# A change to a kernel

A Trainium2 kernel in Tile. Each change is traced through the code before it is run; then its result is given, and at the end why.

## The inputs

From the reference program:

~~~python
D_MODEL = 1024
BATCH = 1
SEQ = 256
DEPTH = 1
DEC_BATCH = 1
DEC_SEQ = 2048
PAST_LEN = 128
GLA_HEADS = 4
GLA_WIDTH = D_MODEL // 2
GLA_DV = GLA_WIDTH // GLA_HEADS
GLA_DK = GLA_DV // 2
GLA_KWIDTH = GLA_HEADS * GLA_DK
GLA_GATE_RANK = 16
GLA_GATE_TAU = 16.0
GLA_CHUNK = 64
SGU_HEADS = 4
SGU_WIDTH = D_MODEL // 4
SGU_HEAD_DIM = SGU_WIDTH // SGU_HEADS
SGU_CHUNK = 128
POOL_WINDOWS = (2, 4, 8, 16)
POOL_GROUPS = len(POOL_WINDOWS)
POOL_WIDTH = D_MODEL // 4
POOL_GROUP_DIM = POOL_WIDTH // POOL_GROUPS
MIX_WIDTH = GLA_WIDTH + SGU_WIDTH + POOL_WIDTH
D_FF = ((8 * D_MODEL // 3 + 127) // 128) * 128
EPS = 1e-6
IN_PARTS = (GLA_KWIDTH, GLA_KWIDTH, GLA_WIDTH, GLA_WIDTH, 2 * GLA_GATE_RANK,
            SGU_WIDTH, SGU_WIDTH, POOL_WIDTH)
IN_WIDTH = sum(IN_PARTS)
IN_SPLITS = tuple(int(s) for s in np.cumsum(IN_PARTS)[:-1])
kernel_name = "hybrid_gla_sgu_pool_encoder"
_first_inputs = setup_inputs
_narrow_inputs = setup_inputs
~~~

The reference program's inputs, by name, type and shape:

~~~text
x_prompt: float32 [1, 256, 1024]
x_sample: float32 [1, 2048, 1024]
norm1_g: float32 [1, 1024]
w_in: float32 [1, 1024, 2336]
gla_gate_w2: float32 [1, 2, 16, 256]
gla_gate_b: float32 [1, 2, 256]
gla_norm_g: float32 [1, 512]
sgu_ln_g: float32 [1, 256]
sgu_ln_b: float32 [1, 256]
sgu_w: float32 [1, 4, 128, 128]
sgu_b: float32 [1, 4, 128]
pool_w: float32 [1, 4, 64, 64]
pool_scale: float32 [1, 256]
w_o: float32 [1, 1024, 1024]
norm2_g: float32 [1, 1024]
w_ffn_in: float32 [1, 1024, 5632]
conv_w: float32 [1, 3, 2816]
conv_b: float32 [1, 2816]
w_ffn_out: float32 [1, 2816, 1024]
norm_f: float32 [1024]
~~~

## The kernel

This version passes the check below. Parts that the changes do not touch are left out, as marked.

~~~python
import heapq
from contextlib import ExitStack
import numpy as np
import concourse.bass as bass
import concourse.tile as tile
from concourse import mybir
from concourse._compat import with_exitstack
F32 = mybir.dt.float32
F32R = mybir.dt.float32r
U8 = mybir.dt.uint8
AF = mybir.ActivationFunctionType
ALU = mybir.AluOpType
PSUM = bass.MemoryType.PSUM
DRAM = bass.MemoryType.DRAM
P = 128
D = 1024
KD = D // P
S_SAMPLE = 2048
S_PROMPT = 256
T = S_SAMPLE + S_PROMPT
NT = T // P
DFF = 2816
NJ = DFF // P
EPS = 1e-6
W1C = 1312
W2C = 1024
NRAW = 4
G1 = (0, 512, 896, 1312)
PARTS = (5, 5, 4, 4, 4)
CW = 388
C_ID = 0
C_TF = 128
C_TB = 256
C_MF = 384
C_MB = 512
C_CI = 640
C_IW = 642
C_EL = 644
C_ER = 660
C_N = 676
V_G1 = 0
V_SO = 8
V_G2 = 16
V_NF = 24
V_SB = 32
V_CW = 36
V_CB = V_CW + 3 * NJ
V_N = V_CB + NJ
BLOCKS = [
# ... lines 50 to 53 left out
SUPERS = [(12, 4), (8, 4), (16, 2), (4, 4), (0, 4)]
class Pipe:
    def __init__(self):
        self.pos, self.n, self.heap = 0, 0, []
    def add(self, gen, delay=0):
        self.n += 1
        heapq.heappush(self.heap, (self.pos + delay, self.n, gen))
# ... lines 61 to 67 left out
    def tick(self):
        self.pos += 1
        while self.heap and self.heap[0][0] <= self.pos:
            self.step()
    def flush(self):
        while self.heap:
            self.step()
@with_exitstack
def trunk(ctx: ExitStack, tc: tile.TileContext, xT, wa, wb, gw2, gb, rows, wsT, plw, wo, w1, w2, vec, cst, yT):
    nc = tc.nc
    V, SC, GP, TE, SY = nc.vector, nc.scalar, nc.gpsimd, nc.tensor, nc.sync
    const = ctx.enter_context(tc.tile_pool(name="const", bufs=1))
    rawp = ctx.enter_context(tc.tile_pool(name="rawp", bufs=NRAW, side="right"))
    psp = ctx.enter_context(tc.tile_pool(name="psp", bufs=1, space=PSUM))
    dr = ctx.enter_context(tc.tile_pool(name="dr", bufs=1, space=DRAM))
    ctx.enter_context(tc.manual_schedule(engines={mybir.EngineType.PE}))
    def ps(name):
        return psp.tile([P, 512], F32, tag="ps", name=name, bufs=5)
    def pmt(name):
        return psp.tile([P, 512], F32, tag="pm", name=name, bufs=3)
    def rawt(name):
        return rawp.tile([P, 1024], F32, tag="raw", name=name)
    d_q = [dr.tile([P, 512], F32, name=f"dq{i}") for i in range(NT)]
    d_o = [dr.tile([P, 512], F32, name=f"do{i}") for i in range(NT)]
    d_e = [dr.tile([P, 512], F32, name=f"de{i}") for i in range(NT)]
    d_c = [dr.tile([P, 2, 2, P], F32, name=f"dc{i}") for i in range(NT)]
    d_w = [dr.tile([P, KD, P], F32, name=f"dw{c}") for c in range(KD)]
    d_x = {s: dr.tile([P, KD, n * P], F32, name=f"dx{s}") for s, n in SUPERS}
    cs = const.tile([P, C_N], F32, name="cs")
    vc = const.tile([P, V_N], F32, name="vc")
    ident = cs[:, C_ID:C_ID + P]
    tri = const.tile([P, 2, P], F32R, name="tri")
    msk = const.tile([P, 2, P], U8, name="msk")
    ones = const.tile([P, P], F32, name="ones")
    V.memset(ones, 1.0)
    mhalf = const.tile([P, 8], F32, name="mhalf")
    V.memset(mhalf, -0.5)
    rr = const.tile([P, NT], F32, name="rr")
    rh = const.tile([P, NT], F32, name="rh")
    cc = const.tile([P, NT, 4], F32, name="cc")
    def split(hi, lo, src, scale=None):
        if scale is None:
            SC.activation(hi, src, AF.Copy)
            V.tensor_tensor(out=lo, in0=src, in1=hi.bitcast(F32), op=ALU.subtract)
        else:
            SC.activation(hi, src, AF.Copy, scale=scale)
            V.scalar_tensor_tensor(out=lo, in0=src, scalar=scale, in1=hi.bitcast(F32),
                                   op0=ALU.mult, op1=ALU.subtract)
    def mm3(out, lh, ll, rhs_h, rhs_l, first, last):
        TE.matmul(out, lh, rhs_h, start=first, stop=False)
        TE.matmul(out, lh, rhs_l, start=False, stop=False)
        TE.matmul(out, ll, rhs_h, start=False, stop=last)
    h4 = lambda t_: t_.rearrange("p (h d) -> p h d", h=4)
    v4 = lambda t_: t_.rearrange("p (h e d) -> p h e d", h=4, e=2)
    pipe = Pipe()
    SC.preload_act_table_set("natural_log_exp_and_others")
    pre = {}
    with ExitStack() as st:
        wp = st.enter_context(tc.tile_pool(name="s1w", bufs=1))
        sp = st.enter_context(tc.tile_pool(name="s1", bufs=2))
        wh = [wp.tile([P, 2, W1C], F32R, name=f"wk{k}") for k in range(KD)]
        XW = 16 + P
        PAD = 8
        xs, post = {}, {}
        def load1(i):
            xt = sp.tile([P, KD, P], F32, tag="xt", name="xt")
            SY.dma_start(out=xt, in_=xT[i])
            xs[i] = [xt]
        def prep1(i):
            xt = xs[i][0]
            xh = sp.tile([P, KD, P], F32R, tag="xh", name="xh")
            xl = sp.tile([P, KD, P], F32R, tag="xl", name="xl")
            split(xh, xl, xt)
            sq = sp.tile([P, KD, P], F32, tag="sq", name="sq", bufs=1)
            SC.activation(sq, xt, AF.Square)
            GP.tensor_tensor(out=sq[:, 0:4], in0=sq[:, 0:4], in1=sq[:, 4:8], op=ALU.add)
            GP.tensor_tensor(out=sq[:, 0:2], in0=sq[:, 0:2], in1=sq[:, 2:4], op=ALU.add)
            GP.tensor_tensor(out=sq[:, 0], in0=sq[:, 0], in1=sq[:, 1], op=ALU.add)
            xs[i] = (xh, xl, sq)
# ... lines 147 to 164 left out
        for r in range(3):
            SY.dma_start(out=zr[32 * r:32 * r + 32, 0:512], in_=gw2)
        SY.dma_start(out=zr[96:98, 0:512], in_=gb)
        zw = wp.tile([98, 512], F32R, name="zw")
        SC.activation(zw, zr[:, 0:512], AF.Copy)
        V.tensor_tensor(out=zw[32:64], in0=zr[32:64, 0:512], in1=zw[32:64].bitcast(F32), op=ALU.subtract)
        zl = sp.tile([98, 512], F32R, tag="qd", name="zl")
        V.tensor_tensor(out=zl[96:98], in0=zr[96:98, 0:512], in1=zw[96:98].bitcast(F32), op=ALU.subtract)
        SY.dma_start(out=zw[97:98].bitcast(F32), in_=zl[97:98].bitcast(F32))
        pw = wp.tile([P, 2, P], F32, name="pw")
        SY.dma_start(out=pw, in_=plw)
        NZ = 2
        af = [wp.tile([P, 512], F32, name=f"af{i}") for i in range(NZ)]
        ab = [wp.tile([P, 512], F32, name=f"ab{i}") for i in range(NZ)]
        for t_ in af + ab:
            GP.memset(t_, 0.0)
        lrs = [wp.tile([98, P], F32R, name=f"lrs{i}") for i in range(NZ)]
        for t_ in lrs:
            GP.memset(t_[96:98].bitcast(F32), 1.0)
        def stat1(i):
            pss = ps("pss")
            TE.matmul(pss[:, 0:1], xs[i][2][:, 0], ones[:, 0:1], start=True, stop=True)
            ms = sp.tile([P, 1], F32, tag="ms", name="ms")
            V.tensor_scalar(out=ms, in0=pss[:, 0:1], scalar1=1.0 / D, scalar2=EPS, op0=ALU.mult, op1=ALU.add)
            GP.tensor_tensor(out=rr[:, i:i + 1], in0=ms, in1=mhalf[:, 0:1], op=ALU.pow)
            GP.tensor_scalar(out=rh[:, i:i + 1], in0=rr[:, i:i + 1], scalar1=0.5, scalar2=None, op0=ALU.mult)
        def main1(i):
            xh, xl, _ = xs[i]
            p1 = sp.tile([P, W1C], F32, tag="p1", name="p1")
            pm = [pmt(f"pm{g}") for g in range(3)]
            def mm(k, g):
                c0, c1 = G1[g], G1[g + 1]
                mm3(pm[g][:, 0:c1 - c0], xh[:, k], xl[:, k], wh[k][:, 0, c0:c1], wh[k][:, 1, c0:c1], k == 0, k == KD - 1)
                pipe.tick()
            def evac(g):
                c0, c1 = G1[g], G1[g + 1]
                SC.activation(p1[:, c0:c1], pm[g][:, 0:c1 - c0], AF.Copy, scale=rr[:, i:i + 1])
            if i in (0, NT - 1):
                for k in range(KD):
                    for g in (2, 0, 1):
                        mm(k, g)
                    if k == 4:
                        stat1(i)
                for g in (2, 0, 1):
                    evac(g)
                pipe.add(post1(i, p1), 2)
            else:
                for g in (2, 0, 1):
                    for k in range(KD):
                        mm(k, g)
                        if g == 2 and k == 2:
                            stat1(i)
                    evac(g)
                    if g == 2:
                        pipe.add(post1(i, p1), 3)
            return p1
        state = {}
        def post1(i, p1):
# ... lines 223 to 227 left out
            lr3 = sp.tile([P, 3, 32], F32, tag="lr3", name="lr3", bufs=1)
# ... lines 229 to 236 left out
            xp = sp.tile([P, 2, 2 * PAD + P], F32, tag="xp", name="xp", bufs=3)
# ... lines 238 to 241 left out
            e1 = sp.tile([P, 512], F32, tag="e1", name="e1", bufs=1)
# ... lines 243 to 245 left out
            la = sp.tile([P, 512], F32, tag="la", name="la", bufs=1)
            V.scalar_tensor_tensor(out=la, in0=pz, scalar=0.0, in1=e1, op0=ALU.min, op1=ALU.subtract)
            lah = sp.tile([P, 512], F32R, tag="lah", name="lah", bufs=1)
            lal = sp.tile([P, 512], F32R, tag="lal", name="lal", bufs=1)
# ... lines 250 to 271 left out
            qd = sp.tile([P, 512], F32, tag="qd", name="qd")
            kd = sp.tile([P, 512], F32, tag="kd", name="kd")
            SC.activation(qd, pg, AF.Exp)
            SC.activation(kd, pg, AF.Exp, scale=-1.0)
            ee = sp.tile([P, 4, 2], F32, tag="ee", name="ee")
# ... lines 277 to 290 left out
            qT = sp.tile([P, 512], F32, tag="qT", name="qT")
            kT = sp.tile([P, 512], F32, tag="kT", name="kT", bufs=1)
# ... lines 293 to 299 left out
            if not last_of:
                nx = sp.tile([P, 512], F32, tag="sx", name="sx")
# ... lines 302 to 320 left out
            at = sp.tile([P, 512], F32, tag="at", name="at", bufs=1)
# ... lines 322 to 326 left out
            os_ = sp.tile([P, 512], F32, tag="os", name="os", bufs=1)
            SC.activation(os_, po, AF.Copy)
            GP.dma_start(out=d_o[i], in_=os_)
        def pool_tile(i, xp, first, last):
            W = 2 * PAD + P
            s2 = sp.tile([P, 2, W], F32, tag="s2", name="s2", bufs=1)
            s4 = sp.tile([P, 2, W], F32, tag="s4", name="s4", bufs=1)
            s8 = sp.tile([P, W], F32, tag="s8", name="s8", bufs=1)
            s16 = sp.tile([P, W], F32, tag="s16", name="s16", bufs=1)
# ... lines 336 to 339 left out
            dd = sp.tile([P, 2, P], F32, tag="dd", name="dd", bufs=1)
# ... lines 341 to 350 left out
            co = sp.tile([P, 2, 2, P], F32R, tag="co", name="co", bufs=1)
# ... lines 352 to 366 left out
        for i in range(NT):
# ... lines 368 to 375 left out
                pre[k] = rawt("rawb")
                SY.dma_start(out=pre[k], in_=wb[k])
            main1(i)
            if i == NT - 1:
                pipe.flush()
    with ExitStack() as st:
        wp = st.enter_context(tc.tile_pool(name="s2w", bufs=1, reuse_waits="tile"))
        sp = st.enter_context(tc.tile_pool(name="s2", bufs=2, reuse_waits="tile"))
        wh = [wp.tile([P, 2, W2C], F32R, name=f"vk{k}") for k in range(KD)]
        ws = wp.tile([P, 4, P], F32, name="ws")
        rw = wp.tile([P, 512], F32, name="rw")
        xs, ld = {}, {}
        def load2(i):
            xt = sp.tile([P, KD, P], F32, tag="xt", name="xt2", bufs=1)
            SY.dma_start(out=xt, in_=xT[i])
            first_of, last_of = i in (0, 16), i in (15, 17)
            sl = sp.tile([P, 512], F32, tag="sl", name="sl", bufs=3)
            if last_of:
                GP.memset(sl[64:128], 0.0)
            else:
                SY.dma_start(out=sl[64:128], in_=d_e[i][64:128])
            if first_of:
                GP.memset(sl[0:64], 0.0)
            else:
                SY.dma_start(out=sl[0:64], in_=d_e[i - 1][0:64])
            qT = sp.tile([P, 512], F32, tag="qT", name="qT2")
            SY.dma_start(out=qT, in_=d_q[i])
            oi = sp.tile([P, 512], F32, tag="oi", name="oi")
            SY.dma_start(out=oi, in_=d_o[i])
            xh = sp.tile([P, KD, P], F32R, tag="xh", name="xh2")
            xl = sp.tile([P, KD, P], F32R, tag="xl", name="xl2")
            split(xh, xl, xt)
            if not last_of:
                pv_ = ld[i + 1][0]
                for h in range(4):
                    V.scalar_tensor_tensor(out=sl[64:128, h * P:(h + 1) * P], in0=pv_[64:128, h * P:(h + 1) * P],
                                           scalar=cc[64:128, i, h:h + 1], in1=sl[64:128, h * P:(h + 1) * P],
                                           op0=ALU.mult, op1=ALU.add)
            xs[i] = (xh, xl)
            ld[i] = (sl, qT, oi)
        def gla2(i, box):
            sl, qT, oi = ld[i]
            po = ps("po2")
            for h in range(4):
                TE.matmul(po[:, h * P:(h + 1) * P], qT[:, h * P:(h + 1) * P], sl[:, h * P:(h + 1) * P], start=True, stop=True)
            V.tensor_tensor(out=oi, in0=po, in1=oi, op=ALU.add)
            sq = sp.tile([P, 512], F32, tag="sq", name="sq2", bufs=1)
            SC.activation(sq, oi, AF.Square)
            so = sp.tile([P, 4], F32, tag="so", name="so")
            V.tensor_reduce(out=so, in_=h4(sq), axis=mybir.AxisListType.X, op=ALU.add)
            V.tensor_scalar(out=so, in0=so, scalar1=1.0 / P, scalar2=EPS, op0=ALU.mult, op1=ALU.add)
            GP.tensor_tensor(out=so, in0=so, in1=mhalf[:, 0:4], op=ALU.pow)
            V.tensor_scalar(out=so, in0=so, scalar1=rh[:, i:i + 1], scalar2=None, op0=ALU.mult)
            box["so"] = so
            return
            yield 0
        def sgu2(i, pm, mh, ml, t0):
            uv = sp.tile([P, 512], F32, tag="uv", name="uv")
            SC.activation(uv, pm, AF.Gelu_apprx_tanh, scale=rr[:, i:i + 1])
            bs = sp.tile([P, 8], F32, tag="bs", name="bs")
            V.bn_stats(out=bs[:, 0:6], in_=uv[:, 256:512])
            mv = sp.tile([P, 2], F32, tag="mv", name="mv")
            V.bn_aggr(out=mv, in_=bs[:, 0:6])
            V.tensor_scalar(out=mv[:, 1:2], in0=mv[:, 1:2], scalar1=EPS, scalar2=None, op0=ALU.add)
            GP.tensor_tensor(out=mv[:, 1:2], in0=mv[:, 1:2], in1=mhalf[:, 0:1], op=ALU.pow)
            vn = sp.tile([P, 256], F32, tag="vn", name="vn")
            V.tensor_scalar(out=vn, in0=uv[:, 256:512], scalar1=mv[:, 0:1], scalar2=mv[:, 1:2],
                            op0=ALU.subtract, op1=ALU.mult)
            V.tensor_tensor(out=vn, in0=vn, in1=rw[:, 0:256], op=ALU.mult)
            V.tensor_tensor(out=vn, in0=vn, in1=rw[:, 256:512], op=ALU.add)
            yield 8
            pb = ps("pb")
            for h in range(4):
                TE.matmul(pb[:, h * 64:(h + 1) * 64], ws[:, h], vn[:, h * 64:(h + 1) * 64], start=True, stop=True)
            for h in range(4):
                V.scalar_tensor_tensor(out=uv[:, h * 64:(h + 1) * 64], in0=pb[:, h * 64:(h + 1) * 64],
                                       scalar=vc[:, V_SB + h:V_SB + h + 1], in1=uv[:, h * 64:(h + 1) * 64],
                                       op0=ALU.add, op1=ALU.mult)
            yield 4
            pt = ps("ptu")
            for b in range(2):
                TE.transpose(pt[:, b * P:(b + 1) * P], uv[:, b * P:(b + 1) * P], ident)
            split(mh[:, 4:6, t0:t0 + P], ml[:, 4:6, t0:t0 + P], pt[:, 0:256].rearrange("p (b t) -> p b t", t=P))
        def gate2(i, pm, box, mh, ml, t0):
            oi, so = ld[i][2], box["so"]
            th = sp.tile([P, 512], F32, tag="th", name="th")
            SC.activation(th, pm, AF.Tanh, scale=rh[:, i:i + 1])
            V.scalar_tensor_tensor(out=th, in0=th, scalar=1.0, in1=pm, op0=ALU.add, op1=ALU.mult)
            for h in range(4):
                V.scalar_tensor_tensor(out=th[:, h * P:(h + 1) * P], in0=oi[:, h * P:(h + 1) * P],
                                       scalar=so[:, h:h + 1], in1=th[:, h * P:(h + 1) * P], op0=ALU.mult, op1=ALU.mult)
            yield 6
            pt = ps("ptg")
            for b in range(4):
                TE.transpose(pt[:, b * P:(b + 1) * P], th[:, b * P:(b + 1) * P], ident)
            split(mh[:, 0:4, t0:t0 + P], ml[:, 0:4, t0:t0 + P], pt.rearrange("p (b t) -> p b t", t=P))
        def main2(i, first, mh, ml, t0):
            SY.dma_start(out=mh[:, 6:8, t0:t0 + P].bitcast(F32), in_=d_c[i][:, 0])
            SY.dma_start(out=ml[:, 6:8, t0:t0 + P].bitcast(F32), in_=d_c[i][:, 1])
            xh, xl = xs[i]
            box = {}
            pipe.add(gla2(i, box), 2)
            pm = [pmt(f"qm{g}") for g in range(2)]
            def mm(k, g):
                mm3(pm[g], xh[:, k], xl[:, k], wh[k][:, 0, g * 512:(g + 1) * 512], wh[k][:, 1, g * 512:(g + 1) * 512],
                    k == 0, k == KD - 1)
                pipe.tick()
            if first:
                for k in range(KD):
                    for g in (1, 0):
                        mm(k, g)
                pipe.add(sgu2(i, pm[1], mh, ml, t0))
            else:
                for k in range(KD):
                    mm(k, 1)
                pipe.add(sgu2(i, pm[1], mh, ml, t0))
                for k in range(KD):
                    mm(k, 0)
            pipe.add(gate2(i, pm[0], box, mh, ml, t0))
        def wo_load(c):
            raw = rawt("rawp")
            rv = raw.rearrange("p (k n) -> p k n", k=KD)
            SY.dma_start(out=rv, in_=d_w[c])
            oh = sp.tile([P, KD, P], F32R, tag="oh", name="oh")
            ol = sp.tile([P, KD, P], F32R, tag="ol", name="ol")
            split(oh, ol, rv)
            return oh, ol
        def xr_load(s, m, c):
            xr = sp.tile([P, 4, P], F32, tag="xr", name="xr")
            SY.dma_start(out=xr[:, 0:m], in_=xT[s:s + m, :, c].rearrange("i p t -> p i t"))
            return xr
        def out2(s, m, mh, ml):
            n = m * P
            nxt = wo_load(0), xr_load(s, m, 0)
            for c in range(KD):
                (oh, ol), xr = nxt
                if c + 1 < KD:
                    nxt = wo_load(c + 1), xr_load(s, m, c + 1)
                pw_ = pmt("pw")
                for k in range(KD):
                    mm3(pw_[:, 0:n], oh[:, k], ol[:, k], mh[:, k, 0:n], ml[:, k, 0:n], k == 0, k == KD - 1)
                xf = xr.rearrange("p a t -> p (a t)")[:, 0:n]
                V.tensor_tensor(out=xf, in0=pw_[:, 0:n], in1=xf, op=ALU.add)
                GP.dma_start(out=d_x[s][:, c], in_=xf)
        seq = [(s, m, i) for s, m in SUPERS for i in reversed(range(s, s + m))]
        load2(seq[0][2])
        for k in range(KD):
            if k not in pre:
# ... lines 524 to 528 left out
        due = None
        for n, (s, m, i) in enumerate(seq):
            if i == s + m - 1:
                mh = sp.tile([P, KD, 512], F32R, tag="mh", name="mh", bufs=1)
                ml = sp.tile([P, KD, 512], F32R, tag="ml", name="ml", bufs=1)
            if n + 1 < len(seq):
                load2(seq[n + 1][2])
            main2(i, n == 0, mh, ml, (i - s) * P)
            if due is not None:
                out2(*due)
                due = None
            if i == s:
                due = (s, m, mh, ml)
        pipe.flush()
        out2(*due)
    with ExitStack() as st:
        xp_ = st.enter_context(tc.tile_pool(name="fx", bufs=1, reuse_waits="tile"))
        up_ = st.enter_context(tc.tile_pool(name="fu", bufs=1, reuse_waits="tile"))
        sp = st.enter_context(tc.tile_pool(name="fs", bufs=2, reuse_waits="tile"))
        def rsq(x2, off, n):
            acc = None
            for k in range(KD):
                s = sp.tile([P, CW], F32, tag="tm", name="nsq")
                SC.activation(s[:, 0:n], x2[:, k, off:off + n], AF.Square)
                if acc is None:
                    acc = s
                    s = sp.tile([P, CW], F32, tag="nac", name="nac", bufs=1)
                    first = acc
                    acc = s
                elif first is not None:
                    GP.tensor_tensor(out=acc[:, 0:n], in0=first[:, 0:n], in1=s[:, 0:n], op=ALU.add)
                    first = None
                else:
                    GP.tensor_tensor(out=acc[:, 0:n], in0=acc[:, 0:n], in1=s[:, 0:n], op=ALU.add)
            yield
            starts = list(range(0, n - P + 1, P))
            if n % P:
                starts.append(n - P)
            pn = ps("pn")
            nb = len(starts)
            for b, c0 in enumerate(starts):
                TE.matmul(pn[:, b:b + 1], acc[:, c0:c0 + P], ones[:, 0:1], start=True, stop=True)
            r = sp.tile([P, 4], F32, tag="rt", name="rt")
            V.tensor_scalar(out=r[:, 0:nb], in0=pn[:, 0:nb], scalar1=1.0 / D, scalar2=EPS, op0=ALU.mult, op1=ALU.add)
            GP.tensor_tensor(out=r[:, 0:nb], in0=r[:, 0:nb], in1=mhalf[:, 0:nb], op=ALU.pow)
            dg = sp.tile([P, CW], F32, tag="dg", name="dg", bufs=1)
            for b, c0 in enumerate(starts):
                w = min(P, n - b * P)
                V.tensor_scalar(out=dg[:, b * P:b * P + w], in0=ident[:, P - w:P], scalar1=r[:, b:b + 1], scalar2=None, op0=ALU.mult)
            yield
            pr = ps("pr")
            TE.matmul(pr[:, 0:n], ones, dg[:, 0:n], start=True, stop=True)
            yield pr
        def run(g):
            out = None
            for out in g:
                pass
            return out
        def load_chunk(segs, slot):
            x2 = xp_.tile([P, KD, CW], F32, tag=f"x2{slot}", name="x2", bufs=1)
            col, outs = 0, []
            for (base, S, s0, n) in segs:
                lo, hi = s0 - 1, s0 + n + 1
                if lo < 0:
                    GP.memset(x2[:, :, col:col + 1], 0.0)
                if hi > S:
                    GP.memset(x2[:, :, col + n + 1:col + n + 2], 0.0)
                for s, m in SUPERS:
                    a, e = max(lo, s * P - base, 0), min(hi, (s + m) * P - base, S)
                    if a < e:
                        o = base - s * P
                        SY.dma_start(out=x2[:, :, col + a - lo:col + e - lo], in_=d_x[s][:, :, o + a:o + e])
                outs.append((col + 1, n, base + s0))
                col += n + 2
            return x2, col, outs
        def norm_chunk(x2, ni, slot):
            pr = run(rsq(x2, 0, ni))
            hh = xp_.tile([P, KD, CW], F32R, tag=f"hh{slot}", name="hh", bufs=1)
            hl = xp_.tile([P, KD, CW], F32R, tag=f"hl{slot}", name="hl", bufs=1)
            for k in range(KD):
                tm = sp.tile([P, CW], F32, tag="tm", name="tm")
                V.scalar_tensor_tensor(out=tm[:, 0:ni], in0=x2[:, k, 0:ni], scalar=vc[:, V_G2 + k:V_G2 + k + 1],
                                       in1=pr[:, 0:ni], op0=ALU.mult, op1=ALU.mult)
                split(hh[:, k, 0:ni], hl[:, k, 0:ni], tm[:, 0:ni])
            return hh, hl
        fw = {}
        def prep1_(j):
            out = []
            for e in range(2):
                raw = rawt("rawf")
                rv = raw.rearrange("p (k n) -> p k n", k=KD)
                SY.dma_start(out=rv, in_=w1[j][:, e])
                fh = up_.tile([P, KD, P], F32R, tag="fh", name="fh", bufs=3)
                fl = up_.tile([P, KD, P], F32R, tag="fl", name="fl", bufs=3)
                split(fh, fl, rv)
                out.append((fh, fl))
            fw[j] = out
        def ffn1(j, hs, us):
            (ah, al), (gh, gl) = fw.pop(j)
            out = []
            for (hh, hl, ni) in hs:
                no = ni - 2
                pa = pmt("fa")
                for k in range(KD):
                    mm3(pa[:, 0:ni], ah[:, k], al[:, k], hh[:, k, 0:ni], hl[:, k, 0:ni], k == 0, k == KD - 1)
                pu = ps("fu")
                for k in range(KD):
                    mm3(pu[:, 0:no], gh[:, k], gl[:, k], hh[:, k, 1:1 + no], hl[:, k, 1:1 + no], k == 0, k == KD - 1)
                t0 = sp.tile([P, CW], F32, tag="t0", name="t0")
                cw = lambda e: vc[:, V_CW + e * NJ + j:V_CW + e * NJ + j + 1]
                SC.activation(t0[:, 0:no], pa[:, 1:1 + no], AF.Identity, scale=cw(1), bias=vc[:, V_CB + j:V_CB + j + 1])
                V.scalar_tensor_tensor(out=t0[:, 0:no], in0=pa[:, 0:no], scalar=cw(0), in1=t0[:, 0:no], op0=ALU.mult, op1=ALU.add)
                V.scalar_tensor_tensor(out=t0[:, 0:no], in0=pa[:, 2:2 + no], scalar=cw(2), in1=t0[:, 0:no], op0=ALU.mult, op1=ALU.add)
                SC.activation(t0[:, 0:no], t0[:, 0:no], AF.Silu)
                V.tensor_tensor(out=t0[:, 0:no], in0=t0[:, 0:no], in1=pu[:, 0:no], op=ALU.mult)
                uh = up_.tile([P, CW - 2], F32R, tag="uh", name="uh", bufs=2 * PARTS[0] + 2)
                ul = up_.tile([P, CW - 2], F32R, tag="ul", name="ul", bufs=2 * PARTS[0] + 2)
                split(uh[:, 0:no], ul[:, 0:no], t0[:, 0:no])
                out.append((uh, ul))
            us[j] = out
        gw = {}
        def prep2(j0, n, c):
            raw = rawt("rawg")
            rv = raw.rearrange("p (k n) -> p k n", k=KD)[:, 0:n]
            SY.dma_start(out=rv, in_=w2[c][:, j0:j0 + n])
            gh = up_.tile([P, PARTS[0], P], F32R, tag="gh", name="gh", bufs=2)
            gl = up_.tile([P, PARTS[0], P], F32R, tag="gl", name="gl", bufs=2)
            split(gh[:, 0:n], gl[:, 0:n], rv)
            gw[j0, c] = gh, gl
        def ffn2(j0, n, c, xs, us):
            gh, gl = gw.pop((j0, c))
            for q, (x2, ni, outs) in xs:
                no = ni - 2
                py = pmt("py")
                for k in range(n):
                    uh, ul = us[j0 + k][q]
                    mm3(py[:, 0:no], gh[:, k], gl[:, k], uh[:, 0:no], ul[:, 0:no], k == 0, k == n - 1)
                V.tensor_tensor(out=x2[:, c, 1:1 + no], in0=py[:, 0:no], in1=x2[:, c, 1:1 + no], op=ALU.add)
        def finish(x2, ni, outs):
            no = ni - 2
            pr = run(rsq(x2, 1, no))
            for k in range(KD):
                V.scalar_tensor_tensor(out=x2[:, k, 1:1 + no], in0=x2[:, k, 1:1 + no], scalar=vc[:, V_NF + k:V_NF + k + 1],
                                       in1=pr[:, 0:no], op0=ALU.mult, op1=ALU.mult)
                if k % 4 == 3:
                    for (col, n, t) in outs:
                        SY.dma_start(out=yT[:, k - 3:k + 1, t:t + n], in_=x2[:, k - 3:k + 1, col:col + n])
        starts = [sum(PARTS[:q]) for q in range(len(PARTS))]
        prep1_(0)
        xs = [load_chunk(segs, q) for q, segs in enumerate(BLOCKS[0])]
        hs = [norm_chunk(x2, ni, q) + (ni,) for q, (x2, ni, outs) in enumerate(xs)]
        late = []
        for bi, blk in enumerate(BLOCKS):
            final = bi == len(BLOCKS) - 1
            us = {}
            todo = list(range(NJ))
            if not final:
                nxs = [load_chunk(segs, 2 * ((bi + 1) % 2) + q) for q, segs in enumerate(BLOCKS[bi + 1])]
            for q, n in enumerate(PARTS):
                j0 = starts[q]
                while todo and todo[0] < min(j0 + n + 1, NJ):
                    j = todo.pop(0)
                    if j + 1 < NJ:
                        prep1_(j + 1)
                    elif not final:
                        prep1_(0)
                    ffn1(j, hs, us)
                    if j == 1:
                        for a in late:
                            finish(*a)
                        late = []
                lastq = q == len(PARTS) - 1
                if lastq and not final:
                    hs = [norm_chunk(x2, ni, q_) + (ni,) for q_, (x2, ni, outs) in enumerate(nxs)]
                xe = list(enumerate(xs))
                jobs = [(c, xe) for c in range(KD)]
                if lastq and final:
                    jobs = [(c, [e]) for e in xe for c in range(KD)]
                prep2(j0, n, jobs[0][0])
                for t_, (c, sel) in enumerate(jobs):
                    if t_ + 1 < len(jobs):
                        prep2(j0, n, jobs[t_ + 1][0])
                    ffn2(j0, n, c, sel, us)
                    if lastq and final and c == KD - 1:
                        finish(*sel[0][1])
            if not final:
                late = xs
                xs = nxs
def _consts():
    c = np.zeros((P, C_N), np.float32)
    t = np.arange(P)
    c[:, C_ID:C_ID + P] = np.eye(P)
    s, i = t[:, None], t[None, :]
    c[:, C_TF:C_TF + P] = (1.0 * ((i >= 64) & (s >= 64) & (s <= i)) - 1.0 * ((i < 64) & (s > i) & (s < 64))) / 16.0
    c[:, C_TB:C_TB + P] = (1.0 * ((i < 64) & (s >= i) & (s < 64)) - 1.0 * ((i >= 64) & (s >= 64) & (s < i))) / 16.0
    c[:, C_MF:C_MF + P] = s <= i
    c[:, C_MB:C_MB + P] = s >= i
    c[:, C_CI:C_CI + 2] = (t[:, None] // 64 == np.arange(2)[None]) / 16.0
    win = np.array([[2, 8], [4, 16]])
    for half in range(2):
        rows = slice(64 * half, 64 * half + 64)
        for b in range(2):
            w = int(win[half, b])
            h = w // 2
            c[rows, C_IW + b] = 1.0 / w
            for u in range(8):
                left = min(u, h) + h
                right = h + min(h, 8 - u)
                c[rows, C_EL + 8 * b + u] = w / left
                c[rows, C_ER + 8 * b + u] = w / right
    return c
def kernel(**inputs):
# ... lines 741 to 766 left out
    so = np.concatenate([g["gla_norm_g"][0], np.ones(256, f), g["pool_scale"][0]])
# ... lines 768 to 774 left out
    args = [nc.dram_tensor(f"in_{n}", a.shape, mybir.dt.from_np(a.dtype), kind="ExternalInput").ap() for n, a in arrays.items()]
    y = nc.dram_tensor("out_y", (P, KD, T), F32, kind="ExternalOutput").ap()
# ... lines 777 to 784 left out
~~~

## The check

Each version is built for the chip and then run in the instruction-level simulator with its race detector on. The run must end, and the outputs must be finite and agree with the reference within bounds. A version can fail by a data race, a semaphore race, a deadlock, NaN or inf, wrong values, a read of memory that it has not written, or a refusal by the build. The simulator fills memory that was never written with NaN and refuses most reads of bytes that still belong to an earlier tile. Tile gives a tile its slot at its first write; tiles of one tag take their slots in the order in which the code first writes them, while other ready work may be reordered; a deadlock over slots is found when the kernel is built.

## Change 1, to the kernel above

~~~diff
--- before.py
+++ after.py
@@ -122,21 +122,26 @@
     pipe = Pipe()
     SC.preload_act_table_set("natural_log_exp_and_others")
     pre = {}
-    with ExitStack() as st:
-        wp = st.enter_context(tc.tile_pool(name="s1w", bufs=1))
-        sp = st.enter_context(tc.tile_pool(name="s1", bufs=2))
+    def pool(name, bufs, side=None):
+        return tc.alloc_tile_pool(name=name, bufs=bufs, side=side, reuse_waits="tile")
+    xpool = pool("xpool", 2)
+    if True:
+        w1p = pool("s1w", 1)
+        wp = w1p
+        s1p = pool("s1", 2, "right")
+        sp = s1p
         wh = [wp.tile([P, 2, W1C], F32R, name=f"wk{k}") for k in range(KD)]
         XW = 16 + P
         PAD = 8
         xs, post = {}, {}
         def load1(i):
-            xt = sp.tile([P, KD, P], F32, tag="xt", name="xt")
+            xt = xpool.tile([P, KD, P], F32, tag="xt", name="xt")
             SY.dma_start(out=xt, in_=xT[i])
             xs[i] = [xt]
         def prep1(i):
             xt = xs[i][0]
-            xh = sp.tile([P, KD, P], F32R, tag="xh", name="xh")
-            xl = sp.tile([P, KD, P], F32R, tag="xl", name="xl")
+            xh = xpool.tile([P, KD, P], F32R, tag="xh", name="xh")
+            xl = xpool.tile([P, KD, P], F32R, tag="xl", name="xl")
             split(xh, xl, xt)
             sq = sp.tile([P, KD, P], F32, tag="sq", name="sq", bufs=1)
             SC.activation(sq, xt, AF.Square)
@@ -165,20 +170,20 @@
         for r in range(3):
             SY.dma_start(out=zr[32 * r:32 * r + 32, 0:512], in_=gw2)
         SY.dma_start(out=zr[96:98, 0:512], in_=gb)
-        zw = wp.tile([98, 512], F32R, name="zw")
+        zw = sp.tile([98, 512], F32R, name="zw", bufs=1)
         SC.activation(zw, zr[:, 0:512], AF.Copy)
         V.tensor_tensor(out=zw[32:64], in0=zr[32:64, 0:512], in1=zw[32:64].bitcast(F32), op=ALU.subtract)
         zl = sp.tile([98, 512], F32R, tag="qd", name="zl")
         V.tensor_tensor(out=zl[96:98], in0=zr[96:98, 0:512], in1=zw[96:98].bitcast(F32), op=ALU.subtract)
         SY.dma_start(out=zw[97:98].bitcast(F32), in_=zl[97:98].bitcast(F32))
-        pw = wp.tile([P, 2, P], F32, name="pw")
+        pw = sp.tile([P, 2, P], F32, name="pw", bufs=1)
         SY.dma_start(out=pw, in_=plw)
         NZ = 2
-        af = [wp.tile([P, 512], F32, name=f"af{i}") for i in range(NZ)]
-        ab = [wp.tile([P, 512], F32, name=f"ab{i}") for i in range(NZ)]
+        af = [sp.tile([P, 512], F32, name=f"af{i}", bufs=1) for i in range(NZ)]
+        ab = [sp.tile([P, 512], F32, name=f"ab{i}", bufs=1) for i in range(NZ)]
         for t_ in af + ab:
             GP.memset(t_, 0.0)
-        lrs = [wp.tile([98, P], F32R, name=f"lrs{i}") for i in range(NZ)]
+        lrs = [sp.tile([98, P], F32R, name=f"lrs{i}", bufs=1) for i in range(NZ)]
         for t_ in lrs:
             GP.memset(t_[96:98].bitcast(F32), 1.0)
         def stat1(i):
@@ -376,20 +381,24 @@
                 pre[k] = rawt("rawb")
                 SY.dma_start(out=pre[k], in_=wb[k])
             main1(i)
-            if i == NT - 1:
-                pipe.flush()
-    with ExitStack() as st:
-        wp = st.enter_context(tc.tile_pool(name="s2w", bufs=1, reuse_waits="tile"))
-        sp = st.enter_context(tc.tile_pool(name="s2", bufs=2, reuse_waits="tile"))
+        w1p.release()
+    if True:
+        w2p = pool("s2w", 1)
+        wp = w2p
+        s2p = pool("s2", 2)
+        sp2 = s2p
         wh = [wp.tile([P, 2, W2C], F32R, name=f"vk{k}") for k in range(KD)]
         ws = wp.tile([P, 4, P], F32, name="ws")
         rw = wp.tile([P, 512], F32, name="rw")
         xs, ld = {}, {}
+        ready = pipe.pos + 34
+        def hold(d):
+            return max(d, ready - pipe.pos)
         def load2(i):
-            xt = sp.tile([P, KD, P], F32, tag="xt", name="xt2", bufs=1)
+            xt = xpool.tile([P, KD, P], F32, tag="xt", name="xt2")
             SY.dma_start(out=xt, in_=xT[i])
             first_of, last_of = i in (0, 16), i in (15, 17)
-            sl = sp.tile([P, 512], F32, tag="sl", name="sl", bufs=3)
+            sl = sp2.tile([P, 512], F32, tag="sl", name="sl", bufs=3)
             if last_of:
                 GP.memset(sl[64:128], 0.0)
             else:
@@ -398,12 +407,12 @@
                 GP.memset(sl[0:64], 0.0)
             else:
                 SY.dma_start(out=sl[0:64], in_=d_e[i - 1][0:64])
-            qT = sp.tile([P, 512], F32, tag="qT", name="qT2")
+            qT = sp2.tile([P, 512], F32, tag="qT", name="qT2")
             SY.dma_start(out=qT, in_=d_q[i])
-            oi = sp.tile([P, 512], F32, tag="oi", name="oi")
+            oi = sp2.tile([P, 512], F32, tag="oi", name="oi")
             SY.dma_start(out=oi, in_=d_o[i])
-            xh = sp.tile([P, KD, P], F32R, tag="xh", name="xh2")
-            xl = sp.tile([P, KD, P], F32R, tag="xl", name="xl2")
+            xh = xpool.tile([P, KD, P], F32R, tag="xh", name="xh2")
+            xl = xpool.tile([P, KD, P], F32R, tag="xl", name="xl2")
             split(xh, xl, xt)
             if not last_of:
                 pv_ = ld[i + 1][0]
@@ -419,9 +428,9 @@
             for h in range(4):
                 TE.matmul(po[:, h * P:(h + 1) * P], qT[:, h * P:(h + 1) * P], sl[:, h * P:(h + 1) * P], start=True, stop=True)
             V.tensor_tensor(out=oi, in0=po, in1=oi, op=ALU.add)
-            sq = sp.tile([P, 512], F32, tag="sq", name="sq2", bufs=1)
+            sq = sp2.tile([P, 512], F32, tag="sq", name="sq2", bufs=1)
             SC.activation(sq, oi, AF.Square)
-            so = sp.tile([P, 4], F32, tag="so", name="so")
+            so = sp2.tile([P, 4], F32, tag="so", name="so")
             V.tensor_reduce(out=so, in_=h4(sq), axis=mybir.AxisListType.X, op=ALU.add)
             V.tensor_scalar(out=so, in0=so, scalar1=1.0 / P, scalar2=EPS, op0=ALU.mult, op1=ALU.add)
             GP.tensor_tensor(out=so, in0=so, in1=mhalf[:, 0:4], op=ALU.pow)
@@ -429,16 +438,16 @@
             box["so"] = so
             return
             yield 0
-        def sgu2(i, pm, mh, ml, t0):
-            uv = sp.tile([P, 512], F32, tag="uv", name="uv")
+        def sgu2(i, pm, get, t0):
+            uv = sp2.tile([P, 512], F32, tag="uv", name="uv")
             SC.activation(uv, pm, AF.Gelu_apprx_tanh, scale=rr[:, i:i + 1])
-            bs = sp.tile([P, 8], F32, tag="bs", name="bs")
+            bs = sp2.tile([P, 8], F32, tag="bs", name="bs")
             V.bn_stats(out=bs[:, 0:6], in_=uv[:, 256:512])
-            mv = sp.tile([P, 2], F32, tag="mv", name="mv")
+            mv = sp2.tile([P, 2], F32, tag="mv", name="mv")
             V.bn_aggr(out=mv, in_=bs[:, 0:6])
             V.tensor_scalar(out=mv[:, 1:2], in0=mv[:, 1:2], scalar1=EPS, scalar2=None, op0=ALU.add)
             GP.tensor_tensor(out=mv[:, 1:2], in0=mv[:, 1:2], in1=mhalf[:, 0:1], op=ALU.pow)
-            vn = sp.tile([P, 256], F32, tag="vn", name="vn")
+            vn = sp2.tile([P, 256], F32, tag="vn", name="vn")
             V.tensor_scalar(out=vn, in0=uv[:, 256:512], scalar1=mv[:, 0:1], scalar2=mv[:, 1:2],
                             op0=ALU.subtract, op1=ALU.mult)
             V.tensor_tensor(out=vn, in0=vn, in1=rw[:, 0:256], op=ALU.mult)
@@ -451,27 +460,34 @@
                 V.scalar_tensor_tensor(out=uv[:, h * 64:(h + 1) * 64], in0=pb[:, h * 64:(h + 1) * 64],
                                        scalar=vc[:, V_SB + h:V_SB + h + 1], in1=uv[:, h * 64:(h + 1) * 64],
                                        op0=ALU.add, op1=ALU.mult)
-            yield 4
+            yield hold(4)
+            mh, ml = get()
             pt = ps("ptu")
             for b in range(2):
                 TE.transpose(pt[:, b * P:(b + 1) * P], uv[:, b * P:(b + 1) * P], ident)
             split(mh[:, 4:6, t0:t0 + P], ml[:, 4:6, t0:t0 + P], pt[:, 0:256].rearrange("p (b t) -> p b t", t=P))
-        def gate2(i, pm, box, mh, ml, t0):
+        def gate2(i, pm, box, get, t0):
             oi, so = ld[i][2], box["so"]
-            th = sp.tile([P, 512], F32, tag="th", name="th")
+            th = sp2.tile([P, 512], F32, tag="th", name="th")
             SC.activation(th, pm, AF.Tanh, scale=rh[:, i:i + 1])
             V.scalar_tensor_tensor(out=th, in0=th, scalar=1.0, in1=pm, op0=ALU.add, op1=ALU.mult)
             for h in range(4):
                 V.scalar_tensor_tensor(out=th[:, h * P:(h + 1) * P], in0=oi[:, h * P:(h + 1) * P],
                                        scalar=so[:, h:h + 1], in1=th[:, h * P:(h + 1) * P], op0=ALU.mult, op1=ALU.mult)
-            yield 6
+            yield hold(6)
+            mh, ml = get()
             pt = ps("ptg")
             for b in range(4):
                 TE.transpose(pt[:, b * P:(b + 1) * P], th[:, b * P:(b + 1) * P], ident)
             split(mh[:, 0:4, t0:t0 + P], ml[:, 0:4, t0:t0 + P], pt.rearrange("p (b t) -> p b t", t=P))
-        def main2(i, first, mh, ml, t0):
+        def pool2(i, get, t0):
+            mh, ml = get()
             SY.dma_start(out=mh[:, 6:8, t0:t0 + P].bitcast(F32), in_=d_c[i][:, 0])
             SY.dma_start(out=ml[:, 6:8, t0:t0 + P].bitcast(F32), in_=d_c[i][:, 1])
+            return
+            yield
+        def main2(i, n, get, t0):
+            pipe.add(pool2(i, get, t0), hold(6))
             xh, xl = xs[i]
             box = {}
             pipe.add(gla2(i, box), 2)
@@ -480,31 +496,32 @@
                 mm3(pm[g], xh[:, k], xl[:, k], wh[k][:, 0, g * 512:(g + 1) * 512], wh[k][:, 1, g * 512:(g + 1) * 512],
                     k == 0, k == KD - 1)
                 pipe.tick()
-            if first:
+            if n == 0:
                 for k in range(KD):
                     for g in (1, 0):
                         mm(k, g)
-                pipe.add(sgu2(i, pm[1], mh, ml, t0))
+                pipe.add(sgu2(i, pm[1], get, t0))
             else:
                 for k in range(KD):
                     mm(k, 1)
-                pipe.add(sgu2(i, pm[1], mh, ml, t0))
+                pipe.add(sgu2(i, pm[1], get, t0))
                 for k in range(KD):
                     mm(k, 0)
-            pipe.add(gate2(i, pm[0], box, mh, ml, t0))
+            pipe.add(gate2(i, pm[0], box, get, t0))
         def wo_load(c):
             raw = rawt("rawp")
             rv = raw.rearrange("p (k n) -> p k n", k=KD)
             SY.dma_start(out=rv, in_=d_w[c])
-            oh = sp.tile([P, KD, P], F32R, tag="oh", name="oh")
-            ol = sp.tile([P, KD, P], F32R, tag="ol", name="ol")
+            oh = box2["o"].tile([P, KD, P], F32R, tag="oh", name="oh")
+            ol = box2["o"].tile([P, KD, P], F32R, tag="ol", name="ol")
             split(oh, ol, rv)
             return oh, ol
         def xr_load(s, m, c):
-            xr = sp.tile([P, 4, P], F32, tag="xr", name="xr")
+            xr = box2["o"].tile([P, 4, P], F32, tag="xr", name="xr")
             SY.dma_start(out=xr[:, 0:m], in_=xT[s:s + m, :, c].rearrange("i p t -> p i t"))
             return xr
-        def out2(s, m, mh, ml):
+        def out2(s, m, get, between=None):
+            mh, ml = get()
             n = m * P
             nxt = wo_load(0), xr_load(s, m, 0)
             for c in range(KD):
@@ -514,9 +531,21 @@
                 pw_ = pmt("pw")
                 for k in range(KD):
                     mm3(pw_[:, 0:n], oh[:, k], ol[:, k], mh[:, k, 0:n], ml[:, k, 0:n], k == 0, k == KD - 1)
+                    if between is not None:
+                        pipe.tick()
                 xf = xr.rearrange("p a t -> p (a t)")[:, 0:n]
                 V.tensor_tensor(out=xf, in0=pw_[:, 0:n], in1=xf, op=ALU.add)
                 GP.dma_start(out=d_x[s][:, c], in_=xf)
+        box2 = {}
+        def getter(s):
+            def get():
+                if "o" not in box2:
+                    s1p.release()
+                    box2["o"] = pool("s2o", 2, "right")
+                if s not in box2:
+                    box2[s] = tuple(box2["o"].tile([P, KD, 512], F32R, tag=f"m{a}", name=f"m{a}", bufs=1) for a in "hl")
+                return box2[s]
+            return get
         seq = [(s, m, i) for s, m in SUPERS for i in reversed(range(s, s + m))]
         load2(seq[0][2])
         for k in range(KD):
@@ -529,30 +558,31 @@
         due = None
         for n, (s, m, i) in enumerate(seq):
             if i == s + m - 1:
-                mh = sp.tile([P, KD, 512], F32R, tag="mh", name="mh", bufs=1)
-                ml = sp.tile([P, KD, 512], F32R, tag="ml", name="ml", bufs=1)
+                get = getter(s)
             if n + 1 < len(seq):
                 load2(seq[n + 1][2])
-            main2(i, n == 0, mh, ml, (i - s) * P)
+            main2(i, n, get, (i - s) * P)
             if due is not None:
                 out2(*due)
                 due = None
             if i == s:
-                due = (s, m, mh, ml)
+                due = (s, m, get)
         pipe.flush()
-        out2(*due)
-    with ExitStack() as st:
-        xp_ = st.enter_context(tc.tile_pool(name="fx", bufs=1, reuse_waits="tile"))
-        up_ = st.enter_context(tc.tile_pool(name="fu", bufs=1, reuse_waits="tile"))
-        sp = st.enter_context(tc.tile_pool(name="fs", bufs=2, reuse_waits="tile"))
+        s2p.release()
+        w2p.release()
+        xpool.release()
+    if True:
+        xp_ = pool("fx", 1)
+        spf = pool("fs", 2)
+        wp_ = pool("fw", 1)
         def rsq(x2, off, n):
             acc = None
             for k in range(KD):
-                s = sp.tile([P, CW], F32, tag="tm", name="nsq")
+                s = spf.tile([P, CW], F32, tag="tm", name="nsq")
                 SC.activation(s[:, 0:n], x2[:, k, off:off + n], AF.Square)
                 if acc is None:
                     acc = s
-                    s = sp.tile([P, CW], F32, tag="nac", name="nac", bufs=1)
+                    s = spf.tile([P, CW], F32, tag="nac", name="nac", bufs=1)
                     first = acc
                     acc = s
                 elif first is not None:
@@ -560,7 +590,7 @@
                     first = None
                 else:
                     GP.tensor_tensor(out=acc[:, 0:n], in0=acc[:, 0:n], in1=s[:, 0:n], op=ALU.add)
-            yield
+            yield 20
             starts = list(range(0, n - P + 1, P))
             if n % P:
                 starts.append(n - P)
@@ -568,22 +598,17 @@
             nb = len(starts)
             for b, c0 in enumerate(starts):
                 TE.matmul(pn[:, b:b + 1], acc[:, c0:c0 + P], ones[:, 0:1], start=True, stop=True)
-            r = sp.tile([P, 4], F32, tag="rt", name="rt")
+            r = spf.tile([P, 4], F32, tag="rt", name="rt")
             V.tensor_scalar(out=r[:, 0:nb], in0=pn[:, 0:nb], scalar1=1.0 / D, scalar2=EPS, op0=ALU.mult, op1=ALU.add)
             GP.tensor_tensor(out=r[:, 0:nb], in0=r[:, 0:nb], in1=mhalf[:, 0:nb], op=ALU.pow)
-            dg = sp.tile([P, CW], F32, tag="dg", name="dg", bufs=1)
+            dg = spf.tile([P, CW], F32, tag="dg", name="dg", bufs=1)
             for b, c0 in enumerate(starts):
                 w = min(P, n - b * P)
                 V.tensor_scalar(out=dg[:, b * P:b * P + w], in0=ident[:, P - w:P], scalar1=r[:, b:b + 1], scalar2=None, op0=ALU.mult)
-            yield
+            yield 8
             pr = ps("pr")
             TE.matmul(pr[:, 0:n], ones, dg[:, 0:n], start=True, stop=True)
-            yield pr
-        def run(g):
-            out = None
-            for out in g:
-                pass
-            return out
+            return pr
         def load_chunk(segs, slot):
             x2 = xp_.tile([P, KD, CW], F32, tag=f"x2{slot}", name="x2", bufs=1)
             col, outs = 0, []
@@ -601,16 +626,16 @@
                 outs.append((col + 1, n, base + s0))
                 col += n + 2
             return x2, col, outs
-        def norm_chunk(x2, ni, slot):
-            pr = run(rsq(x2, 0, ni))
+        def norm_chunk(x2, ni, slot, res):
+            pr = yield from rsq(x2, 0, ni)
             hh = xp_.tile([P, KD, CW], F32R, tag=f"hh{slot}", name="hh", bufs=1)
             hl = xp_.tile([P, KD, CW], F32R, tag=f"hl{slot}", name="hl", bufs=1)
             for k in range(KD):
-                tm = sp.tile([P, CW], F32, tag="tm", name="tm")
+                tm = spf.tile([P, CW], F32, tag="tm", name="tm")
                 V.scalar_tensor_tensor(out=tm[:, 0:ni], in0=x2[:, k, 0:ni], scalar=vc[:, V_G2 + k:V_G2 + k + 1],
                                        in1=pr[:, 0:ni], op0=ALU.mult, op1=ALU.mult)
                 split(hh[:, k, 0:ni], hl[:, k, 0:ni], tm[:, 0:ni])
-            return hh, hl
+            res.append((hh, hl, ni))
         fw = {}
         def prep1_(j):
             out = []
@@ -618,8 +643,8 @@
                 raw = rawt("rawf")
                 rv = raw.rearrange("p (k n) -> p k n", k=KD)
                 SY.dma_start(out=rv, in_=w1[j][:, e])
-                fh = up_.tile([P, KD, P], F32R, tag="fh", name="fh", bufs=3)
-                fl = up_.tile([P, KD, P], F32R, tag="fl", name="fl", bufs=3)
+                fh = wp_.tile([P, KD, P], F32R, tag="fh", name="fh", bufs=3)
+                fl = wp_.tile([P, KD, P], F32R, tag="fl", name="fl", bufs=3)
                 split(fh, fl, rv)
                 out.append((fh, fl))
             fw[j] = out
@@ -631,10 +656,12 @@
                 pa = pmt("fa")
                 for k in range(KD):
                     mm3(pa[:, 0:ni], ah[:, k], al[:, k], hh[:, k, 0:ni], hl[:, k, 0:ni], k == 0, k == KD - 1)
+                    pipe.tick()
                 pu = ps("fu")
                 for k in range(KD):
                     mm3(pu[:, 0:no], gh[:, k], gl[:, k], hh[:, k, 1:1 + no], hl[:, k, 1:1 + no], k == 0, k == KD - 1)
-                t0 = sp.tile([P, CW], F32, tag="t0", name="t0")
+                    pipe.tick()
+                t0 = spf.tile([P, CW], F32, tag="t0", name="t0")
                 cw = lambda e: vc[:, V_CW + e * NJ + j:V_CW + e * NJ + j + 1]
                 SC.activation(t0[:, 0:no], pa[:, 1:1 + no], AF.Identity, scale=cw(1), bias=vc[:, V_CB + j:V_CB + j + 1])
                 V.scalar_tensor_tensor(out=t0[:, 0:no], in0=pa[:, 0:no], scalar=cw(0), in1=t0[:, 0:no], op0=ALU.mult, op1=ALU.add)
@@ -663,10 +690,11 @@
                 for k in range(n):
                     uh, ul = us[j0 + k][q]
                     mm3(py[:, 0:no], gh[:, k], gl[:, k], uh[:, 0:no], ul[:, 0:no], k == 0, k == n - 1)
+                    pipe.tick()
                 V.tensor_tensor(out=x2[:, c, 1:1 + no], in0=py[:, 0:no], in1=x2[:, c, 1:1 + no], op=ALU.add)
         def finish(x2, ni, outs):
             no = ni - 2
-            pr = run(rsq(x2, 1, no))
+            pr = yield from rsq(x2, 1, no)
             for k in range(KD):
                 V.scalar_tensor_tensor(out=x2[:, k, 1:1 + no], in0=x2[:, k, 1:1 + no], scalar=vc[:, V_NF + k:V_NF + k + 1],
                                        in1=pr[:, 0:no], op0=ALU.mult, op1=ALU.mult)
@@ -674,18 +702,22 @@
                     for (col, n, t) in outs:
                         SY.dma_start(out=yT[:, k - 3:k + 1, t:t + n], in_=x2[:, k - 3:k + 1, col:col + n])
         starts = [sum(PARTS[:q]) for q in range(len(PARTS))]
+        xs = [load_chunk(segs, q) for q, segs in enumerate(BLOCKS[0])]
+        hs = []
+        for q, (x2, ni, outs) in enumerate(xs):
+            pipe.add(norm_chunk(x2, ni, q, hs), 24 if q == 0 else 28)
         prep1_(0)
-        xs = [load_chunk(segs, q) for q, segs in enumerate(BLOCKS[0])]
-        hs = [norm_chunk(x2, ni, q) + (ni,) for q, (x2, ni, outs) in enumerate(xs)]
-        late = []
+        out2(*due, between=pipe)
+        pipe.flush()
+        box2["o"].release()
+        up_ = pool("fu", 1)
         for bi, blk in enumerate(BLOCKS):
             final = bi == len(BLOCKS) - 1
             us = {}
             todo = list(range(NJ))
-            if not final:
-                nxs = [load_chunk(segs, 2 * ((bi + 1) % 2) + q) for q, segs in enumerate(BLOCKS[bi + 1])]
             for q, n in enumerate(PARTS):
                 j0 = starts[q]
+                lastq = q == len(PARTS) - 1
                 while todo and todo[0] < min(j0 + n + 1, NJ):
                     j = todo.pop(0)
                     if j + 1 < NJ:
@@ -693,13 +725,12 @@
                     elif not final:
                         prep1_(0)
                     ffn1(j, hs, us)
-                    if j == 1:
-                        for a in late:
-                            finish(*a)
-                        late = []
-                lastq = q == len(PARTS) - 1
+                    if j == 10 and not final:
+                        nxs = [load_chunk(segs, 2 * ((bi + 1) % 2) + q_) for q_, segs in enumerate(BLOCKS[bi + 1])]
                 if lastq and not final:
-                    hs = [norm_chunk(x2, ni, q_) + (ni,) for q_, (x2, ni, outs) in enumerate(nxs)]
+                    nhs = []
+                    for q_, (x2, ni, outs) in enumerate(nxs):
+                        pipe.add(norm_chunk(x2, ni, q_, nhs), 1 + 4 * q_)
                 xe = list(enumerate(xs))
                 jobs = [(c, xe) for c in range(KD)]
                 if lastq and final:
@@ -710,10 +741,15 @@
                         prep2(j0, n, jobs[t_ + 1][0])
                     ffn2(j0, n, c, sel, us)
                     if lastq and final and c == KD - 1:
-                        finish(*sel[0][1])
-            if not final:
-                late = xs
-                xs = nxs
+                        pipe.add(finish(*sel[0][1]))
+            if final:
+                pipe.flush()
+            else:
+                for q_, a in enumerate(xs):
+                    pipe.add(finish(*a), 30 + 40 * q_)
+                xs, hs = nxs, nhs
+        for p_ in (up_, wp_, spf, xp_):
+            p_.release()
 def _consts():
     c = np.zeros((P, C_N), np.float32)
     t = np.arange(P)
~~~

### Trace

1. Hunks in order.
 - Pools become explicit: `xpool` (left), `s1w` (left), `s1p` (right, above `rawp`). `xt/xh/xl` move to `xpool`.
 - `zw, pw, af, ab, lrs` move from `wp` to `sp` with `bufs=1`.
 - The flush after tile 17 goes; `w1p.release()` comes; `s2w` and `s2p` open on the left; `ready = pipe.pos + 34`.
 - `load2` takes `xt/xh/xl` from `xpool`, and `xt` now has two slots.
 - `sgu2`, `gate2` and the new `pool2` obtain `mh, ml` through `get()`, after `hold(...)`.
 - `oh, ol, xr, mh, ml` live in `s2o` (right), opened when `s1p` is released.
 - `out2` gains `between`. The last one runs inside stage 3.
 - `rsq`, `norm_chunk`, `finish` become pipe generators, with ticks in `ffn1` and `ffn2`.
 - Next-block loads move to `j == 10`; `fu` opens after `s2o` closes.

2. Stack order. Left goes const, xpool, s1w; s1w is on top when released. Then s2w, s2p, released as `s2p, w2p, xpool`. Right goes rawp, s1p; s1p leaves, s2o enters, and s2o leaves before `fu` opens. The final tuple `(up_, wp_, spf, xp_)` is the reverse of opening. Every release takes the top.

3. Space in stage 2 while s1p lives, in bytes.
 - Const about 5504. xpool 3 x 8192 = 24576. s2w 65536 + 4096 = 69632.
 - s2p: sl 6144, qT 4096, oi 4096, sq 2048, uv 4096, vn 2048, th 4096, small ones about 192; total 26816.
 - rawp 16384.
 - Printed s1p tags: sq 4096, p1 10496, xp 3456, lr3 384, e1/la/lah/lal 8192, qd/kd 8192, qT 4096, kT 2048, sx 4096, at 2048, os 2048, s2/s4/s8/s16 3456, dd 1024, co 2048, zw 2048, pw 1024, af/ab 8192, lrs 1024, small 128; total 68096.
 - Sum 211008 against about 208 KiB. It fits by about 1,800 bytes. A tag in an omitted line could change this; none is printed.

4. Space in stage 3. fx is eight tiles of 12416 = 99328, fs about 9400, fw 24576, const 5504: about 138800. With rawp 16384 and s2o 53248 (oh, ol 8192 each, xr 4096, mh, ml 16384 each) the sum is about 208450, which is about 4 KiB under. After s2o closes, fu adds 24 x 1568 + 10240 = 47872, for about 203100. Both fit.

5. Do rebound names reach pending `post1` generators? `sp` stays bound to s1p because stage 2 uses `sp2` and stage 3 `spf`. `wp`, `wh` and `xs` are rebound; the printed users, `load1`, `main1`, `stat1` and `prep1`, have finished. `pw, zw, af, ab, lrs` keep their names and sit in s1p, which outlives `w1p.release()`. The body of `post1` is partly left out.

6. Does `s1p.release()` come after `post1(17)`? It is added with delay 2. The first `get()` is in `pool2(15)`, at tick `max(6, 34) = 34`. That leaves 32 ticks for its yields, which are in omitted lines. Its printed tiles follow one chain. The margin exceeds one main1 tile (24 ticks), but no printed line closes this completely.

7. Do early loads read unwritten DRAM? The first loads are i = 15 and 14: `d_e[14]`, `d_q[15]`, `d_o[15]`, then `d_e[13]` and `cc[:, 14]`. Their `post1` generators were added at least 48 ticks before. Tiles 17 and 16 are loaded from n = 7 on, far beyond tick 34. `d_c[15]` is read at tick 34.

8. Slots of the held generators. sgu2(15): added at 16, steps at 17 and 25, `hold(4)` gives 9, so 34. sgu2(14): added at 24, steps 25, 33, 37. sgu2(13) is added at 40, so two `uv` slots serve. gate2(15) steps at 17 and 34, gate2(14) at 33 and 39, gate2(13) at 49; two `th` slots serve. `box["so"]` is set by gla2 at delay 2.

9. mh with `bufs=1`. pool2(11) writes the new mh at tick 6 of `main2(11)`, while `gate2(12)` writes the old one at tick 7 and `out2` reads it afterwards. Could this be a cycle? The new tile waits for the PE matmuls of out2, whose `oh/ol` splits come later on ScalarE and VectorE; those are ready work and can go ahead. PE's matmuls and transposes here write only PSUM. The old code likewise issued the new mh DMA before out2. `box2[s]` returns the same pair to all tiles of a super, so no stale pair is read.

10. `load_chunk(BLOCKS[0])` now precedes `out2(*due)`, which writes `d_x[0]` for tiles 0 to 3. Would the load read that tensor unwritten? It depends on `BLOCKS[0]`, whose lines are left out. SUPERS computes the high sample tiles and the prompt first and (0,4) last, which suits a first block at the high end. This stays open; the printed lines show no overlap.

11. Initial norms. Delays 24 and 28, yields 20 and 8: q0 steps at 24, 44, 52; q1 at 28, 48, 56. out2 ticks 64 times, so both append to `hs`, q0 first. `nac` has one slot: q1's first add waits for q0's `pn` matmul at tick 44. PE meanwhile needs `oh(5)` from ScalarE, program-later than q1's squares blocked on `tm`. Those splits are ready and use other tags, so they are not held. `dg` of q1 waits for `pr` of q0 at 52, before q1's `pr` at 56. PE order pn0, pn1, pr0, pr1 has no cycle.

12. Steady blocks. In the last part norms step at 1, 21, 29 and 5, 25, 33 of 64 ticks (8 x 2 x 4), so `nhs` is complete before `hs = nhs`. All `ffn1` of the block precede them, so `hh0/hh1` can be released. Finishes step at 30, 50, 58 and 70, 90, 98; the slot-reusing load at `j == 10` comes after about 350 ticks. `nxs` is set in every non-final block.

13. Final block. `finish` of chunk 0 enters and ends during chunk 1's 32 ticks; chunk 1's enters at the end; `pipe.flush()` drains it before the releases. `return pr` through `yield from` delivers the same PSUM tile, read at once. New operands are legal: GpSimd touches only SBUF, and the Trainium skill's PSUM page bars it from PSUM.

14. Weighing. No certain fault is found. The riskiest new access is the `d_x` load before the last `out2`, followed by `s1p.release()` at tick 34; the SUPERS order and `ready = pipe.pos + 34` support them, with omitted lines deciding. The tight slots (`nac`, `dg`, `mh`) resolve in PE order. The forecast is a pass; a build refusal or an unwritten read is the residual risk.

Verdict before the run: it passes the check (chance of passing: 72 in 100).

### Result

The version passed the check.

## Why change 1 passed

A near version deadlocked:

~~~text
DeadlockException: Deadlock detected!
Tile oh_4716 (needed by I-4718, InstActivation from kernel.py::110) is waiting for a slot of tag 'oh' (without tag= or offset=, a tile's tag is its name) of pool 's2o' (bufs=2); all of that tag's slots are held by oh_4673, oh_4681.
Tile uv_4368 (needed by I-4369, InstActivation from kernel.py::440) is waiting for a slot of tag 'uv' (without tag= or offset=, a tile's tag is its name) of pool 's2' (bufs=2); all of that tag's slots are held by uv_4138, uv_4217.
[cut]
~~~

From that version to this one (the hunks that bear on the fault; 2 others are left out):

~~~diff
--- before.py
+++ after.py
@@ -392,4 +392,7 @@
         rw = wp.tile([P, 512], F32, name="rw")
         xs, ld = {}, {}
+        ready = pipe.pos + 34
+        def hold(d):
+            return max(d, ready - pipe.pos)
         def load2(i):
             xt = xpool.tile([P, KD, P], F32, tag="xt", name="xt2")
@@ -436,5 +439,5 @@
             return
             yield 0
-        def sgu2(i, pm, get, t0, d):
+        def sgu2(i, pm, get, t0):
             uv = sp2.tile([P, 512], F32, tag="uv", name="uv")
             SC.activation(uv, pm, AF.Gelu_apprx_tanh, scale=rr[:, i:i + 1])
@@ -458,5 +461,5 @@
                                        scalar=vc[:, V_SB + h:V_SB + h + 1], in1=uv[:, h * 64:(h + 1) * 64],
                                        op0=ALU.add, op1=ALU.mult)
-            yield 4 + d
+            yield hold(4)
             mh, ml = get()
             pt = ps("ptu")
@@ -485,6 +488,5 @@
             yield
         def main2(i, n, get, t0):
-            d = max(0, 30 - 16 * n)
-            pipe.add(pool2(i, get, t0), 6 + d)
+            pipe.add(pool2(i, get, t0), hold(6))
             xh, xl = xs[i]
             box = {}
@@ -499,12 +501,12 @@
                     for g in (1, 0):
                         mm(k, g)
-                pipe.add(sgu2(i, pm[1], get, t0, d))
+                pipe.add(sgu2(i, pm[1], get, t0))
             else:
                 for k in range(KD):
                     mm(k, 1)
-                pipe.add(sgu2(i, pm[1], get, t0, d))
+                pipe.add(sgu2(i, pm[1], get, t0))
                 for k in range(KD):
                     mm(k, 0)
-            pipe.add(gate2(i, pm[0], box, get, t0, d))
+            pipe.add(gate2(i, pm[0], box, get, t0))
         def wo_load(c):
             raw = rawt("rawp")
~~~

The place that broke in the near version is tag `uv`, two slots in `s2`. TensorE is under `manual_schedule`, so its order is as written. Take ticks from the start of `main2(15)`, each yield counted from its step (`step` is left out).

Here `yield hold(4)` puts the last step of `sgu2(15)` at 25 + 9 = 34 and of `sgu2(14)` at 33 + 4 = 37. `sgu2(13)` first writes its `uv` at 41, after both pairs of transposes have been issued.

The near version used `d = max(0, 30 - 16 * n)` with `yield 4 + d`. `sgu2(15)` ended at 25 + 34 = 59 and `sgu2(14)` at 33 + 18 = 51. `sgu2(13)` still began at 41, and its `pb` matmuls stood at 49. They need `vn` made from the third `uv`. That `uv` waits for transposes issued later on TensorE: a cycle.

The message agrees: `uv_4368` waits on `uv_4138` and `uv_4217`, likely tiles 13, 15 and 14. The `oh` line is likely a consequence, since the `out2` matmuls that free `oh` queue behind the blocked TensorE.

The rule here, `uv` slots held until their last reader on the in-order TensorE, comes from the code and the message.

On a chip. No chip run of this version is shown, and a pass in the simulator leaves that open.

The trace in hindsight. The forecast was right. Step 8 decided it: its ticks 34, 37, 39, 40 and 49 recount correctly and close `uv` and `th`.

Step 12 is false in "after about 350 ticks". With two chunks, 11 `ffn1` calls give 352 ticks, and the first part's `ffn2` adds 8 x 2 x 5 = 80, so the load at `j == 10` comes after 432. The conclusion stands.

Step 14 lists "(`nac`, `dg`, `mh`)" as the tight slots and omits `uv`, the one that broke nearby.

Steps 3, 5, 6 and 10 leaned on left-out lines. The pass settles for the checker the room beside `s1p`, the end of `post1(17)` before `s1p.release()`, and the early `d_x` loads against `BLOCKS[0]`.

To carry over. When a software pipeline delays the step that frees a tile, compare that step's tick on the in-order engine with the tick at which the tile that reuses the slot is first needed there. A delay computed per tile should be checked over the first few tiles against `bufs`.
